# A change to a kernel

A Trainium2 kernel in Tile for eight cores. Each change is traced through the code before it is run; then its result is given, and at the end why.

## The inputs

From the reference program:

~~~python
D_MODEL = 2048
BATCH = 1
SEQ = 512
DEPTH = 1
CHUNK = 64
WINDOW = 128
WIN_CHUNKS = WINDOW // CHUNK
HEAD_DIM = 64
ATTN_WIDTH = D_MODEL // 2
N_Q_HEADS = ATTN_WIDTH // HEAD_DIM
N_KV_HEADS = 2
Q_PER_KV = N_Q_HEADS // N_KV_HEADS
KV_WIDTH = N_KV_HEADS * HEAD_DIM
POOL_WIDTH = D_MODEL - ATTN_WIDTH
POOL_WINDOWS = (2, 4, 8, 16)
N_POOL_GROUPS = len(POOL_WINDOWS)
POOL_GROUP = POOL_WIDTH // N_POOL_GROUPS
MIX_WIDTH = ATTN_WIDTH + POOL_WIDTH
MIX_IN = ATTN_WIDTH + 2 * KV_WIDTH + POOL_WIDTH
N_MEM = 256
X_HEADS = 4
X_HEAD_DIM = 128
X_WIDTH = X_HEADS * X_HEAD_DIM
N_GROUPS = 4
EXPERTS_PER_GROUP = 8
N_EXPERTS = N_GROUPS * EXPERTS_PER_GROUP
TOP_K = 2
D_FF_EXPERT = D_MODEL // 4
MOE_BLOCK = 128
EPS = 1e-6
NEG_INF = -1e30
kernel_name = "hybrid_swa_pool_memxattn_hmoe"
~~~

The reference program's inputs, by name, type and shape, before any split over the cores:

~~~text
x: bfloat16 [1, 512, 2048]
mem: bfloat16 [1, 256, 2048]
mix_norm_g: bfloat16 [1, 2048]
w_in: bfloat16 [1, 2048, 2304]
q_norm_g: bfloat16 [1, 64]
k_norm_g: bfloat16 [1, 64]
sink_logits: bfloat16 [1, 16]
pool_w: bfloat16 [1, 4, 256, 256]
pool_scale: bfloat16 [1, 1024]
w_out: bfloat16 [1, 2048, 2048]
xattn_norm_g: bfloat16 [1, 2048]
mem_norm_g: bfloat16 [1, 2048]
xq_w: bfloat16 [1, 2048, 512]
xkv_w: bfloat16 [1, 2048, 1024]
xq_norm_g: bfloat16 [1, 128]
xk_norm_g: bfloat16 [1, 128]
xo_w: bfloat16 [1, 512, 2048]
ffn_norm_g: bfloat16 [1, 2048]
router_group_w: bfloat16 [1, 2048, 4]
router_group_b: bfloat16 [1, 4]
router_expert_w: bfloat16 [1, 4, 2048, 8]
router_expert_b: bfloat16 [1, 4, 8]
expert_w_gate: bfloat16 [1, 32, 2048, 512]
expert_w_up: bfloat16 [1, 32, 2048, 512]
expert_w_down: bfloat16 [1, 32, 512, 2048]
~~~

## The kernel

This version passes the check below. Parts that the changes do not touch are left out, as marked.

~~~python
import concourse.bass as bass
import concourse.tile as tile
from concourse import mybir
from concourse.libnrt import PhysicalAddress, get_dma_mask_from_physical, logical_to_physical_core_id
_N_CORES = 8
BF = mybir.dt.bfloat16
F32 = mybir.dt.float32
F16 = mybir.dt.float16
U32 = mybir.dt.uint32
I32 = mybir.dt.int32
ALU = mybir.AluOpType
ACTF = mybir.ActivationFunctionType
AX = mybir.AxisListType
GROUPS = [list(range(8))]
EPS = 1e-6
_DBG = None
def bc(ap, d, n):
    a = ap.unsqueeze(d)
    sh = list(a.shape)
    sh[d] = n
    return a.broadcast_to(sh)
def dbg(name, ap):
    if _DBG is not None:
        _DBG(name, ap)
def input_shard_spec():
    return {}
def kernel(tc, ins, outs):
    nc = tc.nc
    out = outs[0]
    with tc.sbuf_pool(name="const", bufs=1) as cp, tc.sbuf_pool(name="big", bufs=9) as bigp, \
            tc.psum_pool(name="pacc", bufs=4) as pacc, tc.psum_pool(name="pmm", bufs=4) as pmm, \
            tc.tile_pool(name="dram", bufs=1, space=bass.MemoryType.DRAM) as dp:
        _body(tc, nc, ins, out, cp, bigp, pacc, pmm, dp)
def _body(tc, nc, ins, out, cp, bigp, pacc, pmm, dp):
    V, S, G, T = nc.vector, nc.scalar, nc.gpsimd, nc.tensor
    pid = nc.partition_id()
    order_dep = mybir.DependencyInfo(mybir.DependencyClass.NoSync, mybir.DependencyReason.DATA)
    sync_dep = mybir.DependencyInfo(mybir.DependencyClass.Sync, mybir.DependencyReason.DATA)
    def order(later, earlier):
        tc.add_manual_dep(later.ins, earlier.ins.name, order_dep, reason="queue order")
        return later
    def big(shape, dt, name):
        return bigp.tile(shape, dt, name=name, tag="big")
# ... lines 44 to 52 left out
    gmr = wp.tile([32, 128], BF, name="gmr")
    nc.scalar.dma_start(out=gmr[0:16, :], in_=ins["mix_norm_g"][0].rearrange("(k p) -> k p", p=128))
    nc.scalar.dma_start(out=gmr[16:32, :], in_=ins["mem_norm_g"][0].rearrange("(k p) -> k p", p=128))
    psr = wp.tile([8, 128], BF, name="psr")
    nc.scalar.dma_start(out=psr[:], in_=ins["pool_scale"][0].rearrange("(k p) -> k p", p=128))
    w_in = ins["w_in"][0].rearrange("(k p) n -> p k n", p=128)
    kvh = pid // 4
    last_a = None
    def load_a(dst, src):
        nonlocal last_a
        d = nc.sync.dma_start(out=dst, in_=src)
        if last_a is not None:
            order(d, last_a)
        last_a = d
    for b in range(2):
# ... lines 68 to 70 left out
        for c in (2 * b, 2 * b + 1):
            ks = slice(c * 4, c * 4 + 4)
            load_a(wA[:, ks, 0:128], w_in[:, ks, bass.ds(pid * 128, 128)])
            load_a(wA[:, ks, 128:192], w_in[:, ks, bass.ds(kvh * 64 + 1024, 64)])
            load_a(wA[:, ks, 192:256], w_in[:, ks, bass.ds(kvh * 64 + 1152, 64)])
            load_a(wA[:, ks, 256:384], w_in[:, ks, bass.ds(pid * 128 + 1280, 128)])
    half = pid % 2
    hd = pid // 2
    memt, m32 = m1[:, 0:2048], m1[:, 4096:8192].bitcast(F32)
    m2 = big([128, 8192], BF, "m2")
# ... lines 81 to 88 left out
    def bcrow(src, n, name, pool=None):
        t = (pool or wp).tile([128, n], BF, name=name)
        load_a(t[:], bc(src, 0, 128))
        return t
# ... lines 93 to 98 left out
    def paced(ahead, dst, src, after=None):
        d = nc.sync.dma_start(out=dst, in_=src)
        if len(stream) >= ahead:
            tc.add_manual_dep(d.ins, stream[-ahead].ins.name, sync_dep, reason="pace the weight stream")
        if after is not None:
            tc.add_manual_dep(d.ins, after.ins.name, sync_dep, reason="leave the DMA engines to the send")
        stream.append(d)
    def load(dst, src, pieces, n, after=None, ahead=4):
        m = n // pieces
        for i in range(pieces):
            paced(ahead, dst[:, i * m:(i + 1) * m, :], src[:, i * m:(i + 1) * m, :], after)
    def load_cols(dst, src):
        for k in range(4):
            for h in range(2):
                c = slice(h * 1024, (h + 1) * 1024)
                paced(4, dst[:, k, c], src[:, k, c])
# ... lines 115 to 124 left out
    xo_t = cp.tile([128, 1024], BF, name="xo_t")
    for hf in range(2):
        load_a(xo_t[hf * 64:(hf + 1) * 64, :], ins["x"][0][bass.ds(pid * 64, 64), hf * 1024:(hf + 1) * 1024])
    rw = cp.tile([128, 4, 36 * 4], BF, name="rw")
    rwt = [rw[:, :, 0:16].rearrange("p b (i e) -> p b i e", e=4)] + [rw[:, :, 16 + 32 * g:48 + 32 * g].rearrange("p b (i e) -> p b i e", e=8) for g in range(4)]
# ... lines 130 to 133 left out
    rb = cp.tile([64, 36], BF, name="rb")
# ... lines 135 to 138 left out
    ident = cp.tile([128, 128], F32, name="ident")
    identb = cp.tile([128, 128], BF, name="identb")
    dji = cp.tile([128, 128], F32, name="dji")
    G.iota(dji[:], pattern=[[1, 128]], base=0, channel_multiplier=-1, allow_small_or_imprecise_dtypes=True)
    V.tensor_scalar(out=ident[:], in0=dji[:], scalar1=0.0, scalar2=None, op0=ALU.is_equal)
    idone = V.tensor_copy(out=identb[:], in_=ident[:])
    gm = cp.tile([128, 32], F32, name="gm")
    pg = pmm.tile([128, 32], BF, name="pg", tag="mm")
    T.transpose(pg[:], gmr[:], identb[0:32, 0:32])
    V.tensor_copy(out=gm[:], in_=pg[:])
    psc = cp.tile([128, 8], F32, name="psc")
    pg2 = pmm.tile([128, 8], BF, name="pg2", tag="mm")
    T.transpose(pg2[:], psr[:], identb[0:8, 0:8])
    V.tensor_copy(out=psc[:], in_=pg2[:])
    mhalf = cp.tile([128, 8], F32, name="mhalf")
    G.memset(mhalf[:], -0.5)
    def rsq(dst, src, n):
        V.tensor_scalar(out=dst, in0=src, scalar1=1.0 / n, scalar2=EPS, op0=ALU.mult, op1=ALU.add)
        G.tensor_tensor(out=dst, in0=dst, in1=mhalf[:, 0:dst.shape[1]], op=ALU.pow)
    scj = wp.tile([128, 2048], BF, name="scj")
    oneb = wp.tile([1, 64], BF, name="oneb")
    G.memset(oneb[:], 1.0)
    xng = cp.tile([128, 1024], BF, name="xng")
    fng = cp.tile([128, 1024], BF, name="fng")
    ssx = cp.tile([128, 4], F32, name="ssx")
    ssm = cp.tile([128, 1], F32, name="ssm")
    acc = [pacc.tile([128, 512], F32, name=f"accA{t}", tag="acc") for t in range(4)]
    xhl = [None] * 16
    turned = [None] * 16
    def prep(k):
        ptr = pmm.tile([128, 512], BF, name="ptr", tag="mm")
        for t in range(4):
            T.transpose(ptr[:, t * 128:(t + 1) * 128], xt[:, t, k * 128:(k + 1) * 128], identb[:])
        xh = rp.tile([128, 512], BF, name="xh", tag="xh", bufs=4)
        xl = rp.tile([128, 512], BF, name="xl", tag="xl", bufs=4)
        S.activation(out=xh[:], in_=ptr[:], func=ACTF.Copy, scale=gm[:, k:k + 1])
        turned[k] = V.scalar_tensor_tensor(out=xl[:], in0=ptr[:], scalar=gm[:, k:k + 1], in1=xh[:], op0=ALU.mult, op1=ALU.subtract)
        xhl[k] = (xh, xl)
    def mem_turn(j):
        pm = pmm.tile([128, 8, 128], BF, name="pm", tag="mm")
        for i in range(8):
            T.transpose(pm[:, i, :], memt[:, (j * 8 + i) * 128:(j * 8 + i + 1) * 128], identb[:])
        mv = m32[:, j * 1024:(j + 1) * 1024].rearrange("p (k c) -> p k c", c=128)
        V.tensor_tensor(out=mv, in0=pm[:], in1=bc(gm[:, 16 + j * 8:24 + j * 8], 2, 128), op=ALU.mult)
        S.copy(out=mTh[:, j * 8:j * 8 + 8, :], in_=mv)
        G.tensor_tensor(out=mTl[:, j * 8:j * 8 + 8, :], in0=mv, in1=mTh[:, j * 8:j * 8 + 8, :], op=ALU.subtract)
    def gain_row(q, n):
        gt = (xng, fng)[q]
        pgr = pmm.tile([128, 512], F32, name="pgr", tag="mm")
        for hf in range(2):
            T.matmul(pgr[hf * 64:(hf + 1) * 64, :], lhsT=oneb[:], rhs=grow[q][:, hf * 1024 + n * 512:hf * 1024 + (n + 1) * 512], start=True, stop=True)
        (S.copy if n else V.tensor_copy)(out=gt[:, n * 512:(n + 1) * 512], in_=pgr[:])
    prep(0)
    prep(1)
# ... lines 193 to 207 left out
    rx = cp.tile([128, 4], F32, name="rx")
    rsq(rx[:], ssx[:], 2048)
    rsq(ssm[:], ssm[:], 2048)
    jhalf = cp.tile([128, 128], F32, name="jhalf")
    tmpc = wp.tile([128, 128], F32, name="tmpc")
    V.tensor_tensor(out=tmpc[:], in0=dji[:], in1=dji[:], op=ALU.mult)
    V.tensor_scalar(out=jhalf[:], in0=tmpc[:], scalar1=4096.0, scalar2=None, op0=ALU.is_equal)
    V.tensor_tensor(out=jhalf[:], in0=jhalf[:], in1=ident[:], op=ALU.add)
    gk2 = wp.tile([128, 64], F32, name="gk2")
    order(V.scalar_tensor_tensor(out=gk2[:], in0=qg[:], scalar=0.125, in1=kg[:], op0=ALU.mult, op1=ALU.mult), turned[13])
    xg2 = wp.tile([128, 128], F32, name="xg2")
    order(V.tensor_tensor(out=xg2[:], in0=xkg[:], in1=xqg[:], op=ALU.mult), turned[13])
    tbl = wp.tile([128, 8], F32, name="tbl")
    for i in range(4):
        G.memset(tbl[:, 2 * i:2 * i + 2], float(2 ** (i + 1)))
    nslt = wp.tile([128, 16], F32, name="nslt")
    for i in range(16):
        G.memset(nslt[:, i:i + 1], -float(2.0 ** (-(i + 1) / 2.0)))
    wv = wp.tile([128, 1], F32, name="wv")
    V.tensor_copy(out=wv[:], in_=tbl[:, bass.ds(pid, 1)])
    tkv = wp.tile([128, 2, 8], F32, name="tkv")
    G.memset(tkv[:], 0.0)
    G.memset(tkv[:, 0, 0:4], 1.0)
    G.memset(tkv[:, 1, 4:8], 1.0)
    isk = wp.tile([128, 1], F32, name="isk")
    V.tensor_copy(out=isk[:], in_=tkv[:, 0, bass.ds(pid, 1)])
    isv = wp.tile([128, 1], F32, name="isv")
    V.tensor_copy(out=isv[:], in_=tkv[:, 1, bass.ds(pid, 1)])
    nsl = wp.tile([128, 2], F32, name="nsl")
    V.tensor_copy(out=nsl[:], in_=nslt[:, bass.ds(pid * 2, 2)])
    sink2 = wp.tile([128, 2], F32, name="sink2")
    order(V.tensor_copy(out=sink2[:], in_=sinkb[:, bass.ds(pid * 2, 2)]), turned[13])
    nsink = wp.tile([128, 2], F32, name="nsink")
    V.tensor_scalar(out=nsink[:], in0=sink2[:], scalar1=-1.0, scalar2=None, op0=ALU.mult)
    jrow = wp.tile([128, 128], F32, name="jrow", tag="jd")
    G.iota(jrow[:], pattern=[[1, 128]], base=1, channel_multiplier=0, allow_small_or_imprecise_dtypes=True)
    invc = wp.tile([128, 128], F32, name="invc")
    V.tensor_scalar(out=invc[:], in0=jrow[:], scalar1=wv[:, 0:1], scalar2=None, op0=ALU.min)
    V.reciprocal(out=invc[:], in_=invc[:])
    invw = wp.tile([128, 1], F32, name="invw")
    V.reciprocal(out=invw[:], in_=wv[:])
    ge0 = wp.tile([128, 128], F32, name="ge0")
    V.tensor_scalar(out=ge0[:], in0=dji[:], scalar1=0.0, scalar2=None, op0=ALU.is_ge)
    win = wp.tile([128, 128], F32, name="win")
    V.scalar_tensor_tensor(out=win[:], in0=dji[:], scalar=wv[:, 0:1], in1=ge0[:], op0=ALU.is_lt, op1=ALU.mult)
    bd0 = wp.tile([128, 128], F32, name="bd0")
    V.tensor_tensor(out=bd0[:], in0=win[:], in1=invc[:], op=ALU.mult)
    V.tensor_tensor(out=bd0[:], in0=bd0[:], in1=ident[:], op=ALU.subtract)
    bd = wp.tile([128, 128], F32, name="bd")
    V.scalar_tensor_tensor(out=bd[:], in0=win[:], scalar=invw[:, 0:1], in1=ident[:], op0=ALU.mult, op1=ALU.subtract)
    bcm = wp.tile([128, 128], F32, name="bcm")
    V.tensor_scalar(out=tmpc[:], in0=dji[:], scalar1=128.0, scalar2=None, op0=ALU.add)
    V.tensor_scalar(out=bcm[:], in0=tmpc[:], scalar1=wv[:, 0:1], scalar2=invw[:, 0:1], op0=ALU.is_lt, op1=ALU.mult)
    dist = wp.tile([128, 128], F32, name="dist", tag="jd")
    V.tensor_scalar(out=dist[:], in0=dji[:], scalar1=-1.0, scalar2=None, op0=ALU.mult)
    V.tensor_tensor(out=dist[:], in0=dist[:], in1=dji[:], op=ALU.max)
    V.tensor_scalar(out=dist[0:64, 64:128], in0=dji[0:64, 64:128], scalar1=-1.0, scalar2=128.0, op0=ALU.mult, op1=ALU.add)
    bias = wp.tile([128, 2, 2, 128], F32, name="bias")
    for h in range(2):
# ... lines 267 to 269 left out
    prj = wp.tile([128, 4, 384], F32, name="prj")
    for t in range(4):
        if t % 2 == 0:
            S.activation(out=prj[:, t, :], in_=acc[t][:, 0:384], func=ACTF.Copy, scale=rx[:, t:t + 1])
        else:
            V.tensor_scalar(out=prj[:, t, :], in0=acc[t][:, 0:384], scalar1=rx[:, t:t + 1], scalar2=None, op0=ALU.mult)
    dpx = cp.tile([128, 8, 2, 64], BF, name="dpx")
    pd = pmm.tile([128, 512], F32, name="pd", tag="mm")
    for t in range(4):
        T.matmul(pd[:, t * 128:(t + 1) * 128], lhsT=prj[:, t, 256:384], rhs=(bd0 if t == 0 else bd)[:], start=True, stop=(t == 0))
        if t > 0:
            T.matmul(pd[:, t * 128:(t + 1) * 128], lhsT=prj[:, t - 1, 256:384], rhs=bcm[:], start=False, stop=True)
    pdv = pd[:].rearrange("p (s t) -> p s t", t=64)
    S.copy(out=dpx[:, :, 0, :], in_=pdv)
    V.tensor_tensor(out=dpx[:, :, 1, :], in0=pdv, in1=dpx[:, :, 0, :], op=ALU.subtract)
    with tc.collective(replica_groups=GROUPS, shared_outs=[adx], sems=1) as cc:
        inc = cc.remote_dma_broadcast_einops(adx, dpx[:].rearrange("p s c t -> p s (c t)"), remote_sem=cc.sems[0],
                                             rearrange="R p S c -> S p R c")
        cc.wait_inc(cc.sems[0], inc, acquire=[adx])
    load_cols(wo[1], w_out[:, 4:8, :])
    s6 = wp.tile([128, 4, 3], F32, name="s6")
    qT = wp.tile([128, 512], F32, name="qT")
    kT = wp.tile([128, 512], F32, name="kT")
    pqT = pmm.tile([128, 512], F32, name="pqT", tag="mm")
    pkT = pmm.tile([128, 512], F32, name="pkT", tag="mm")
    kn = wp.tile([128, 4, 2, 64], F32, name="kn")
    for b in range(2):
        ts = slice(2 * b, 2 * b + 2)
        sq = rp.tile([128, 2, 3, 64], F32, name="sqk", tag="sqk", bufs=1)
        Pq = prj[:, ts, 0:192].rearrange("p t (h d) -> p t h d", d=64)
        for hh in (slice(2, 3), slice(0, 2)):
            V.tensor_tensor(out=sq[:, :, hh], in0=Pq[:, :, hh], in1=Pq[:, :, hh], op=ALU.mult)
            V.tensor_reduce(out=s6[:, ts, hh], in_=sq[:, :, hh], axis=AX.X, op=ALU.add)
            V.tensor_scalar(out=s6[:, ts, hh], in0=s6[:, ts, hh], scalar1=1.0 / 64, scalar2=EPS, op0=ALU.mult, op1=ALU.add)
            n = hh.stop - hh.start
            G.tensor_tensor(out=s6[:, ts, hh], in0=s6[:, ts, hh], in1=mhalf[:, 0:2 * n].rearrange("p (t h) -> p t h", h=n), op=ALU.pow)
# ... lines 306 to 311 left out
        S.copy(out=qT[:, cs], in_=pqT[:, cs])
        S.copy(out=kT[:, cs], in_=pkT[:, cs])
    vmix = wp.tile([128, 4, 64], F32, name="vmix")
# ... lines 315 to 317 left out
    apx = cp.tile([128, 8, 2, 64], BF, name="apx")
    pkv = pacc.tile([128, 512], F32, name="pkv", tag="acc")
# ... lines 320 to 322 left out
    py = pacc.tile([128, 8, 64], F32, name="py", tag="acc")
# ... lines 324 to 329 left out
    yf = wp.tile([128, 8, 64], F32, name="yf")
    yhl = cp.tile([128, 2, 8, 64], BF, name="yhl")
    V.tensor_tensor(out=yf[:], in0=py[:], in1=bc(psc, 2, 64), op=ALU.mult)
    V.tensor_copy(out=yhl[:, 0], in_=yf[:])
    ylast = V.tensor_tensor(out=yhl[:, 1], in0=yf[:], in1=yhl[:, 0], op=ALU.subtract)
    scs = []
    for h in range(2):
        hs = slice(h * 64, h * 64 + 64)
        sp = pmm.tile([128, 4, 128], F32, name="sp", tag="mm")
        sc = scj[:, h * 1024:(h + 1) * 1024].bitcast(F32).rearrange("p (t c) -> p t c", c=128)
        for t in range(4):
            c0 = t * 128
            T.matmul(sp[64:128, t, :], lhsT=qT[hs, c0 + 64:c0 + 128], rhs=kT[hs, c0:c0 + 128], start=True, stop=True)
            T.matmul(sp[0:64, t, 0:64], lhsT=qT[hs, c0:c0 + 64], rhs=kT[hs, c0:c0 + 64], start=True, stop=True)
            p0 = c0 - 64 if t > 0 else 0
            T.matmul(sp[0:64, t, 64:128], lhsT=qT[hs, c0:c0 + 64], rhs=kT[hs, p0:p0 + 64], start=True, stop=True)
            V.scalar_tensor_tensor(out=sc[:, t, :], in0=sp[:, t, :], scalar=s6[:, t, h:h + 1], in1=bias[:, 1 if t else 0, h, :],
                                   op0=ALU.mult, op1=ALU.add)
        nmx = wp.tile([128, 4], F32, name=f"nmx{h}")
        V.tensor_reduce(out=nmx[:], in_=sc, axis=AX.X, op=ALU.max)
        V.tensor_scalar(out=nmx[:], in0=nmx[:], scalar1=-1.0, scalar2=nsink[:, h:h + 1], op0=ALU.mult, op1=ALU.min)
        es = wp.tile([128, 4], F32, name=f"es{h}")
        den = wp.tile([128, 4], F32, name=f"den{h}")
        for t in range(4):
            S.activation(out=sc[:, t, :], in_=sc[:, t, :], func=ACTF.Exp, bias=nmx[:, t:t + 1], accum_out=den[:, t:t + 1])
        S.activation(out=es[:], in_=nmx[:], func=ACTF.Exp, bias=sink2[:, h:h + 1])
        order(V.tensor_tensor(out=den[:], in0=den[:], in1=es[:], op=ALU.add), ylast)
        V.reciprocal(out=den[:], in_=den[:])
        V.tensor_tensor(out=sc, in0=sc, in1=bc(den[:], 2, 128), op=ALU.mult)
        scs.append(sc)
    prTs = []
    for h in range(2):
        ptp = pmm.tile([128, 4, 128], F32, name="ptp", tag="mm")
        for t in range(4):
            tr = T.transpose(ptp[:, t, :], scs[h][:, t, :], ident[:])
            if h == 0 and t == 0:
                tc.add_manual_dep(tr.ins, last_py.ins.name, order_dep, reason="pooled channels first")
        prT = wp.tile([128, 4, 128], F32, name=f"prT{h}")
        S.copy(out=prT[:, 0:2], in_=ptp[:, 0:2])
        V.tensor_copy(out=prT[:, 2:4], in_=ptp[:, 2:4])
        prTs.append(prT)
    pos_ = [pmm.tile([128, 256], F32, name=f"po{b}", tag="mm") for b in range(2)]
# ... lines 372 to 379 left out
        S.copy(out=apx[:, 4 * b:4 * b + 4, 0, :], in_=pov)
        V.tensor_tensor(out=apx[:, 4 * b:4 * b + 4, 1, :], in0=pov, in1=apx[:, 4 * b:4 * b + 4, 0, :], op=ALU.subtract)
    dbg("apx", apx[:])
    with tc.collective(replica_groups=GROUPS, shared_outs=[arx], sems=1) as cc:
        inc = cc.remote_dma_broadcast_einops(arx, apx[:].rearrange("p s c t -> p s (c t)"), remote_sem=cc.sems[0],
                                             rearrange="R p S c -> S p R c")
        cc.wait_inc(cc.sems[0], inc, acquire=[arx])
    kraw = wp.tile([128, 2, 128], F32, name="kraw")
    S.activation(out=kraw[:], in_=pkv[:, 0:256].rearrange("p (h d) -> p h d", d=128), func=ACTF.Copy, scale=ssm[:, 0:1])
    sk = cp.tile([128, 2], F32, name="sk")
    kj = rp.tile([128, 2, 128], F32, name="kj", tag="sqk", bufs=1)
    V.tensor_tensor(out=kj[:], in0=kraw[:], in1=kraw[:], op=ALU.mult)
    V.tensor_reduce(out=sk[:], in_=kj[:], axis=AX.X, op=ALU.add)
    rsq(sk[:], sk[:], 128)
    kv2 = wp.tile([128, 2, 128], F32, name="kv2")
    pkt = pmm.tile([128, 2, 128], F32, name="pkt", tag="mm")
    for h in range(2):
        V.scalar_tensor_tensor(out=kj[:, h], in0=kraw[:, h], scalar=sk[:, h:h + 1], in1=xg2[:], op0=ALU.mult, op1=ALU.mult)
        T.transpose(pkt[:, h], kj[:, h], ident[:])
    S.activation(out=kv2[:], in_=pkt[:], func=ACTF.Copy, scale=isk[:, 0:1])
    V.scalar_tensor_tensor(out=kv2[:], in0=kraw[:], scalar=isv[:, 0:1], in1=kv2[:], op0=ALU.mult, op1=ALU.add)
    with tc.collective(replica_groups=GROUPS, shared_outs=[kvx], sems=1) as cc:
        inc = cc.remote_dma_broadcast_einops(kvx, kv2[:].rearrange("p a b -> p (a b)"), remote_sem=cc.sems[0],
                                             repeat="R p c -> S p R c")
        cc.wait_inc(cc.sems[0], inc, acquire=[kvx])
    es1.close()
    es2 = ExitStack()
# ... lines 407 to 412 left out
    ew = [[None] * 3 for _ in range(4)]
    mine = {key: ins[key][0, bass.ds(pid * 4, 4)] for key in ("expert_w_gate", "expert_w_up", "expert_w_down")}
    EK = (("expert_w_gate", 16), ("expert_w_up", 16), ("expert_w_down", 4))
    def load_expert(e, q, after=None, ahead=4):
        key, nk = EK[q]
        w = big([128, nk, 8192 // nk], BF, f"ew{e}_{q}")
        load(w, mine[key][e].rearrange("(k p) n -> p k n", p=128), 8, nk, after, ahead)
        ew[e][q] = w
    def load_down(es, lo=0, hi=8, after=None, ahead=4):
        for e in es:
            if lo == 0:
                ew[e][2] = big([128, 4, 2048], BF, f"ew{e}_2")
        for j in range(lo, hi):
            e = es[j % 2]
            n = (0, 2, 1, 3)[j // 2]
            c = slice(n * 512, (n + 1) * 512)
            for k in (0, 2):
                paced(ahead, ew[e][2][:, k:k + 2, c], mine["expert_w_down"][e].rearrange("(k p) n -> p k n", p=128)[:, k:k + 2, c], after)
    load_expert(0, 0)
    load_expert(1, 0)
    po2 = [pacc.tile([128, 512], F32, name=f"po2{n}", tag="acc") for n in range(2)]
    def wout(n, k):
        first = None
        for i in range(2):
            st = arx[:, k, i * 64:(i + 1) * 64] if k < 8 else yhl[:, i, k - 8, :]
            for hf in range(2):
                mm = T.matmul(po2[n][hf * 64:(hf + 1) * 64, :], lhsT=st,
                              rhs=wo[k // 4][:, k % 4, hf * 1024 + n * 512:hf * 1024 + (n + 1) * 512],
                              start=(k == 8 and i == 0), stop=(k == 7 and i == 1))
                first = first or mm
        return first
# ... lines 444 to 450 left out
    class Norm:
        def __init__(self, pfx, grow, strided=False):
            self.strided = strided
            self.grow, self.pfx = grow, pfx
            self.ss = cp.tile([128, 2], F32, name=pfx + "ss")
            self.hT = wp.tile([128, 2, 8, 2, 64], BF, name=pfx + "hT", tag="c4a")
            self.xg = wp.tile([128, 1024], F32, name=pfx + "xg", tag="c4b")
        def part(self, x, n):
            c = slice(n * 512, (n + 1) * 512)
            self.mul = V.tensor_tensor(out=self.xg[:, c], in0=x[:, c], in1=self.grow[:, c], op=ALU.mult)
            junk = wp.tile([128, 512], BF, name="junk", tag="junk")
            pt = pmm.tile([128, 4, 128], F32, name="pt", tag="mm")
            for i in range(4):
                j = n * 4 + i
                src = self.xg[:, c].rearrange("p (q i) -> p i q", i=4)[:, i, :] if self.strided else self.xg[:, j * 128:(j + 1) * 128]
                self.turned = T.transpose(pt[:, i, :], src, ident[:])
            ptv = pt[:].rearrange("p j c -> p (j c)")
# ... lines 468 to 472 left out
        def rstd(self):
            pss = pmm.tile([128, 1], F32, name="pss", tag="mm")
            for n in range(2):
                T.matmul(pss[:], lhsT=jhalf[:], rhs=self.ss[:, n:n + 1], start=(n == 0), stop=(n == 1))
            r = cp.tile([128, 1], F32, name=self.pfx + "r")
            rsq(r[:], pss[:], 2048)
            return r
    KORD = [hf * 8 + j for n in range(2) for hf in range(2) for j in range(n * 4, n * 4 + 4)]
    x1 = wp.tile([128, 1024], F32, name="x1", tag="c4c")
    n1 = Norm("n1", xng)
    for n in range(2):
        c = slice(n * 512, (n + 1) * 512)
        if n:
            for k in range(4, 8):
                order(wout(1, k), n1.turned)
        ad = V.tensor_tensor(out=x1[:, c], in0=po2[n][:], in1=xo_t[:, c], op=ALU.add)
        if n:
            order(ad, n1.mul)
# ... lines 491 to 493 left out
    rwk = cp.tile([128, 4, 4, 36], BF, name="rwk")
    for q, wq in enumerate(rwt):
        lo = 0 if q == 0 else 8 * q - 4
        G.tensor_copy(out=rwk[:, :, :, lo:lo + (8 if q else 4)], in_=wq)
    pq = pacc.tile([128, 512], F32, name="pq", tag="acc")
    for k in KORD:
# ... lines 500 to 508 left out
    qx = wp.tile([128, 2, 128], F32, name="qx")
    S.activation(out=qx[:], in_=pq[:, 0:256].rearrange("p (j d) -> p j d", d=128), func=ACTF.Copy, scale=r1[:, 0:1])
    pqt = pmm.tile([128, 2, 128], F32, name="pqt", tag="mm")
    for j in range(2):
        T.transpose(pqt[:, j, :], qx[:, j, :], ident[:])
    qxT = wp.tile([128, 2, 128], F32, name="qxT")
    S.copy(out=qxT[:], in_=pqt[:])
    qsq = wp.tile([128, 2, 128], F32, name="qsq", tag="c1a")
    V.tensor_tensor(out=qsq[:], in0=qx[:], in1=qx[:], op=ALU.mult)
    sx = cp.tile([128, 2], F32, name="sx")
    V.tensor_reduce(out=sx[:], in_=qsq[:], axis=AX.X, op=ALU.add)
    rsq(sx[:], sx[:], 128)
    XS = 128.0 ** -0.5
    V.tensor_scalar(out=sx[:], in0=sx[:], scalar1=XS, scalar2=None, op0=ALU.mult)
    kvr = kvx.rearrange("p r (h c) -> p r h c", h=2)
    psc2 = pmm.tile([128, 2, 256], F32, name="psc2", tag="mm")
# ... lines 525 to 529 left out
    mx2 = cp.tile([128, 2], F32, name="mx2")
    V.tensor_reduce(out=mx2[:], in_=psc2[:], axis=AX.X, op=ALU.max)
    V.scalar_tensor_tensor(out=mx2[:], in0=mx2[:], scalar=-1.0, in1=sx[:], op0=ALU.mult, op1=ALU.mult)
    pr2 = wp.tile([128, 2, 256], F32, name="pr2", tag="c2a")
    dn2 = cp.tile([128, 2], F32, name="dn2")
    for j in range(2):
        S.activation(out=pr2[:, j, :], in_=psc2[:, j, :], func=ACTF.Exp, bias=mx2[:, j:j + 1], scale=sx[:, j:j + 1], accum_out=dn2[:, j:j + 1])
    V.reciprocal(out=dn2[:], in_=dn2[:])
    ppt = pmm.tile([128, 4, 128], F32, name="ppt", tag="mm")
# ... lines 539 to 541 left out
    p2T = wp.tile([128, 4, 128], F32, name="p2T", tag="c2b")
    S.copy(out=p2T[:, 0:2], in_=ppt[:, 0:2])
    V.tensor_copy(out=p2T[:, 2:4], in_=ppt[:, 2:4])
    pov2 = pmm.tile([128, 2, 128], F32, name="pov2", tag="mm")
    ox = wp.tile([128, 2, 128], F32, name="ox", tag="c1a")
# ... lines 547 to 551 left out
        S.activation(out=ox[:, j], in_=pov2[:, j], func=ACTF.Copy, scale=dn2[:, j:j + 1])
    pox = pmm.tile([128, 2, 128], F32, name="pox", tag="mm")
    for j in range(2):
        T.transpose(pox[:, j, :], ox[:, j, :], ident[:])
    oT = wp.tile([128, 2, 2, 128], BF, name="oT")
    S.copy(out=oT[:, 0], in_=pox[:])
    V.tensor_tensor(out=oT[:, 1], in0=pox[:], in1=oT[:, 0], op=ALU.subtract)
    px = [pacc.tile([128, 512], F32, name=f"px{n}", tag="acc") for n in range(2)]
# ... lines 560 to 566 left out
    x2 = wp.tile([128, 1024], F32, name="x2")
    n2 = Norm("n2", fng, strided=True)
    for n in range(2):
        c = slice(n * 512, (n + 1) * 512)
        V.tensor_tensor(out=x2[:, c], in0=px[n][:], in1=x1[:, c], op=ALU.add)
        n2.part(x2, n)
    r2 = n2.rstd()
    dbg("x2", x2[:])
    pl = pmm.tile([64, 36], F32, name="pl", tag="mm")
    for k in KORD:
        hf, j = k // 8, k % 8
        for i in range(2):
            T.matmul(pl[:], lhsT=n2.hT[:, i, j, hf, :], rhs=rwk[:, hf * 2 + j // 4, j % 4, :], start=(k == KORD[0] and i == 0), stop=(k == KORD[-1] and i == 1))
    gl8 = cp.tile([64, 8], F32, name="gl8")
    V.memset(gl8[:], -3e38)
    V.scalar_tensor_tensor(out=gl8[:, 0:4], in0=pl[:, 0:4], scalar=r2[0:64, 0:1], in1=rb[:, 0:4], op0=ALU.mult, op1=ALU.add)
    lg = wp.tile([64, 36], F32, name="lg")
    V.scalar_tensor_tensor(out=lg[:], in0=pl[:], scalar=r2[0:64, 0:1], in1=rb[:], op0=ALU.mult, op1=ALU.add)
    dbg("lg", lg[:])
    h2b = wp.tile([128, 1024], BF, name="h2b")
    for n in range(2):
        S.activation(out=h2b[:, n * 512:(n + 1) * 512], in_=n2.xg[:, n * 512:(n + 1) * 512], func=ACTF.Copy, scale=r2[:, 0:1])
    hrows = dp.tile([512, 2048], BF, name="hrows")
    gall = wp.tile([64, 8, 64], F16, name="gall")
    hr = hrows[:].rearrange("(r t) (h n c) -> n r h t c", t=64, h=2, n=2)
    gather = tc.collective(replica_groups=GROUPS, shared_outs=[hrows[:], gall[:]], sems=3)
    cc = gather.__enter__()
    def send_rows(n):
        return cc.remote_dma_broadcast_einops(hr[n], h2b[:, n * 512:(n + 1) * 512], remote_sem=cc.sems[n],
                                              repeat="R (h t) c -> S R h t c", sizes=dict(h=2, t=64))
    inc0 = send_rows(0)
    io8 = cp.tile([64, 8], F32, name="io8")
    G.iota(io8[:], pattern=[[1, 8]], base=0, channel_multiplier=0, allow_small_or_imprecise_dtypes=True)
    gm8 = cp.tile([64, 8], F32, name="gm8")
    V.max(out=gm8[:], in_=gl8[:])
    gi8 = cp.tile([64, 8], U32, name="gi8")
    V.max_index(out=gi8[:], in_max=gm8[:], in_values=gl8[:])
    gi = cp.tile([64, 1], F32, name="gi")
    V.tensor_copy(out=gi[:], in_=gi8[:, 0:1])
    ngm = cp.tile([64, 1], F32, name="ngm")
    V.tensor_scalar(out=ngm[:], in0=gm8[:, 0:1], scalar1=-1.0, scalar2=None, op0=ALU.mult)
    ge = cp.tile([64, 4], F32, name="ge")
    gs = cp.tile([64, 1], F32, name="gs")
    S.activation(out=ge[:], in_=lg[:, 0:4], func=ACTF.Exp, bias=ngm[:], accum_out=gs[:])
    oh4 = cp.tile([64, 4], F32, name="oh4")
    V.tensor_scalar(out=oh4[:], in0=io8[:, 0:4], scalar1=gi[:, 0:1], scalar2=None, op0=ALU.is_equal)
    em = cp.tile([64, 4, 8], F32, name="em")
    V.tensor_tensor(out=em[:], in0=lg[:, 4:36].rearrange("p (g e) -> p g e", e=8), in1=bc(oh4[:], 2, 8), op=ALU.mult)
    el = cp.tile([64, 8], F32, name="el")
    V.tensor_reduce(out=el[:], in_=em[:].rearrange("p g e -> p e g"), axis=AX.X, op=ALU.add)
    e8 = cp.tile([64, 8], F32, name="e8")
    V.max(out=e8[:], in_=el[:])
    ei8 = cp.tile([64, 8], U32, name="ei8")
    V.max_index(out=ei8[:], in_max=e8[:], in_values=el[:])
    ei = cp.tile([64, 2], F32, name="ei")
    V.tensor_copy(out=ei[:], in_=ei8[:, 0:2])
    dv = cp.tile([64, 1], F32, name="dv")
    V.tensor_tensor(out=dv[:], in0=e8[:, 1:2], in1=e8[:, 0:1], op=ALU.subtract)
    S.activation(out=dv[:], in_=dv[:], func=ACTF.Exp)
    w1 = cp.tile([64, 2], F32, name="w1")
    V.scalar_tensor_tensor(out=w1[:, 0:1], in0=dv[:], scalar=1.0, in1=gs[:], op0=ALU.add, op1=ALU.mult)
    V.reciprocal(out=w1[:, 0:1], in_=w1[:, 0:1])
    V.tensor_tensor(out=w1[:, 1:2], in0=w1[:, 0:1], in1=dv[:], op=ALU.mult)
    g8 = cp.tile([64, 2, 8], F32, name="g8")
    m8 = cp.tile([64, 2, 8], F32, name="m8")
    for j in range(2):
        V.tensor_scalar(out=g8[:, j, :], in0=io8[:], scalar1=ei[:, j:j + 1], scalar2=w1[:, j:j + 1], op0=ALU.is_equal, op1=ALU.mult)
        V.tensor_scalar(out=m8[:, j, :], in0=io8[:], scalar1=ei[:, j:j + 1], scalar2=None, op0=ALU.is_equal)
    V.tensor_tensor(out=g8[:, 0, :], in0=g8[:, 0, :], in1=g8[:, 1, :], op=ALU.add)
    V.tensor_tensor(out=m8[:, 0, :], in0=m8[:, 0, :], in1=m8[:, 1, :], op=ALU.add)
    gsend = wp.tile([64, 2, 4, 8], F16, name="gsend")
    for q, src in enumerate((m8, g8)):
        V.tensor_tensor(out=gsend[:, q], in0=bc(src[:, 0, :], 1, 4), in1=bc(oh4[:], 2, 8), op=ALU.mult)
    dbg("gsend", gsend[:])
    inc2 = cc.remote_dma_broadcast_einops(gall[:], gsend[:].rearrange("p a g e -> p (a g e)"), remote_sem=cc.sems[2],
                                          repeat="R p c -> S p R c")
    inc1 = send_rows(1)
    cc.wait_inc(cc.sems[2], inc2, acquire=[gall[:]])
    cc.wait_inc(cc.sems[0], inc0, acquire=[hrows[:]])
    cc.wait_inc(cc.sems[1], inc1, acquire=[hrows[:]])
    gather.__exit__(None, None, None)
    ml = cp.tile([64, 8, 4], F16, name="ml")
    V.tensor_copy(out=ml[:], in_=gall[:, :, bass.ds(pid * 4, 4)])
    trg = cp.tile([64, 8, 5], F16, name="trg")
    tid = cp.tile([64, 8], F32, name="tid")
    G.iota(tid[:], pattern=[[64, 8]], base=1, channel_multiplier=1, allow_small_or_imprecise_dtypes=True)
    S.copy(out=trg[:, :, 0], in_=tid[:])
    S.copy(out=trg[:, :, 1:5], in_=gall[:, :, bass.ds(pid * 4 + 32, 4)])
    ustr = cp.tile([64, 64], F16, name="ustr")
    V.tensor_scalar(out=ustr[:], in0=dji[0:64, 0:64], scalar1=0.0, scalar2=None, op0=ALU.is_gt)
    ones = cp.tile([64, 128], F16, name="ones")
    V.memset(ones[:], 1.0)
    ppos = pmm.tile([64, 8, 4], F32, name="ppos", tag="mm")
    T.matmul(ppos[:].rearrange("p r e -> p (r e)"), lhsT=ustr[:], rhs=ml[:].rearrange("p r e -> p (r e)"), start=True, stop=False)
    for r in range(7):
        T.matmul(ppos[:, r + 1:8, :], lhsT=ones[:, 0:64], rhs=bc(ml[:, r, :], 1, 7 - r), start=False, stop=(r == 6))
    pcnt = pmm.tile([64, 32], F32, name="pcnt", tag="mm")
    for r in range(8):
        T.matmul(pcnt[:], lhsT=ones[:, 0:64], rhs=gall[:, r, 0:32], start=(r == 0), stop=(r == 7))
    cmax = cp.tile([64, 1], F32, name="cmax")
    pos0 = cp.tile([64, 8, 4], F32, name="pos0")
    V.tensor_scalar(out=pos0[:], in0=ml[:], scalar1=-4096.0, scalar2=4096.0, op0=ALU.mult, op1=ALU.add)
    pos = cp.tile([64, 8, 4], F16, name="pos")
    V.tensor_tensor(out=pos[:], in0=pos0[:], in1=ppos[:], op=ALU.add)
    io64f = wp.tile([64, 64], F32, name="io64f")
    G.iota(io64f[:], pattern=[[1, 64]], base=0, channel_multiplier=0, allow_small_or_imprecise_dtypes=True)
    io64 = cp.tile([64, 64], F16, name="io64")
    V.tensor_copy(out=io64[:], in_=io64f[:])
    itok = cp.tile([128, 512], F32, name="itok")
    G.iota(itok[:], pattern=[[1, 512]], base=0, channel_multiplier=0, allow_small_or_imprecise_dtypes=True)
    V.tensor_reduce(out=cmax[:], in_=pcnt[:], axis=AX.X, op=ALU.max)
    cmaxi = cp.tile([64, 1], I32, name="cmaxi")
    V.tensor_copy(out=cmaxi[:], in_=cmax[:])
    class Pair:
        pass
    def slots(pr_, pos_ap):
        oh = wp.tile([64, 8, 2, 64], F16, name="oh", tag=f"oh{pr_}")
        e2 = slice(pr_ * 2, pr_ * 2 + 2)
        for b in range(2):
            V.tensor_tensor(out=oh[:, b * 4:b * 4 + 4], in0=bc(pos_ap[:, b * 4:b * 4 + 4, e2], 3, 64),
                            in1=bc(bc(io64[:], 1, 2), 1, 4), op=ALU.is_equal)
        pst = pmm.tile([128, 5], F32, name="pst", tag="mm")
        for r in range(8):
            T.matmul(pst[:], lhsT=oh[:, r].rearrange("p e s -> p (e s)"), rhs=trg[:, r, :], start=(r == 0), stop=(r == 7))
        p = Pair()
        p.sl = rp.tile([128, 3], F32, name="sl", tag=f"sl{pr_}")
        ix = rp.tile([128, 1], U32, name="ix", tag=f"ix{pr_}")
        V.tensor_scalar(out=ix[:], in0=pst[:, 0:1], scalar1=-1.0, scalar2=0.0, op0=ALU.add, op1=ALU.max)
        p.xs = wp.tile([128, 2048], BF, name="xs", tag=("c4c", "c4b")[pr_])
        p.got = G.indirect_dma_start(out=p.xs[:], out_offset=None, in_=hrows[:], in_offset=bass.IndirectOffsetOnAxis(ap=ix[:, 0:1], axis=0))
        V.tensor_scalar(out=p.sl[:, 0:1], in0=pst[:, 0:1], scalar1=-1.0, scalar2=None, op0=ALU.add)
        for q in range(2):
            S.copy(out=p.sl[q * 64:(q + 1) * 64, 2:3], in_=pst[q * 64:(q + 1) * 64, 1 + pr_ * 2 + q:2 + pr_ * 2 + q])
        return p
    def sel_of(p, pr_):
        p.sel = rp.tile([128, 512], BF, name="sel", tag=f"sel{pr_}")
        V.tensor_scalar(out=p.sel[:], in0=itok[:], scalar1=p.sl[:, 0:1], scalar2=None, op0=ALU.is_equal)
    def turn(p, pr_):
        p.xsT = wp.tile([128, 16, 128], BF, name="xsT", tag=("c4a", "c4d")[pr_])
        for b in range(2):
            pt = pmm.tile([128, 8, 128], BF, name="pt", tag="mm")
            for i in range(8):
                k = b * 8 + i
                T.transpose(pt[:, i, :], p.xs[:, k * 128:(k + 1) * 128], identb[:])
            if b == 0:
                S.copy(out=p.xsT[:, 0:8, :], in_=pt[:])
            else:
                V.tensor_copy(out=p.xsT[:, 8:16, :], in_=pt[:])
    def ffn(p, pr_, after_gate=None, after_up=None):
        w = ew
        pgu = [pacc.tile([128, 512], F32, name=f"pgu{q}", tag="acc") for q in range(2)]
        sg = rp.tile([128, 512], F32, name="sg", tag="c2a")
        ab = rp.tile([128, 512], BF, name="ab", tag="ab")
        aT = rp.tile([128, 4, 128], BF, name="aT", tag="aT")
        def proj(q, c):
            for k in range(16):
                for e in range(2):
                    T.matmul(pgu[q][e * 64:(e + 1) * 64, c], lhsT=p.xsT[:, k, e * 64:(e + 1) * 64],
                             rhs=w[pr_ * 2 + e][q][:, k, c], start=(k == 0), stop=(k == 15))
        proj(0, slice(0, 512))
        S.activation(out=sg[:], in_=pgu[0][:], func=ACTF.Silu)
        if after_gate:
            after_gate()
        for b in range(2):
            c = slice(b * 256, (b + 1) * 256)
            proj(1, c)
            V.tensor_tensor(out=ab[:, c], in0=sg[:, c], in1=pgu[1][:, c], op=ALU.mult)
        if after_up:
            after_up()
        for b in range(2):
            pat = pmm.tile([128, 2, 128], BF, name="pat", tag="mm")
            for i in range(2):
                T.transpose(pat[:, i, :], ab[:, (b * 2 + i) * 128:(b * 2 + i + 1) * 128], identb[:])
            S.copy(out=aT[:, b * 2:b * 2 + 2, :], in_=pat[:])
        p.y = wp.tile([128, 2048], BF, name="y", tag=("c4c", "c4b")[pr_])
        for n in (0, 2, 1, 3):
            pyy = pacc.tile([128, 512], F32, name="pyy", tag="acc")
            for k in range(4):
                for e in range(2):
                    T.matmul(pyy[e * 64:(e + 1) * 64, :], lhsT=aT[:, k, e * 64:(e + 1) * 64],
                             rhs=w[pr_ * 2 + e][2][:, k, n * 512:(n + 1) * 512], start=(k == 0), stop=(k == 3))
            if n < 2:
                S.activation(out=p.y[:, n * 512:(n + 1) * 512], in_=pyy[:], func=ACTF.Copy, scale=p.sl[:, 2:3])
            else:
                V.tensor_scalar(out=p.y[:, n * 512:(n + 1) * 512], in0=pyy[:], scalar1=p.sl[:, 2:3], scalar2=None, op0=ALU.mult)
    pairs = [slots(0, pos[:]), slots(1, pos[:])]
    load_expert(3, 0)
    load_expert(2, 1)
    turn(pairs[0], 0)
    sel_of(pairs[0], 0)
    sel_of(pairs[1], 1)
    ffn(pairs[0], 0, after_gate=lambda: load_expert(3, 1), after_up=lambda: (load_down((2, 3)), turn(pairs[1], 1)))
    ffn(pairs[1], 1)
    NQ, CQ = 4, 256
    partb = big([128, NQ, 8, CQ], BF, "part")
    rcvb = big([128, NQ, 8, CQ], BF, "rcv")
    fallb = big([128, NQ, 8, CQ], BF, "fall")
    ov = out[0].rearrange("(r t) (h c) -> h t r c", t=64, h=2)
    def combine(n):
        for s in range(0, 8, 2):
            pc = pacc.tile([128, 2, CQ], F32, name="pc", tag="acc")
            for i in range(2):
                for pr_ in range(2):
                    for hf in range(2):
                        T.matmul(pc[hf * 64:(hf + 1) * 64, i, :], lhsT=pairs[pr_].sel[:, (s + i) * 64:(s + i + 1) * 64],
                                 rhs=pairs[pr_].y[:, hf * 1024 + n * CQ:hf * 1024 + (n + 1) * CQ], start=(pr_ == 0), stop=(pr_ == 1))
            if s % 4 == 0:
                S.copy(out=partb[:, n, s:s + 2, :], in_=pc[:])
            else:
                V.tensor_copy(out=partb[:, n, s:s + 2, :], in_=pc[:])
        inc = cc.remote_dma_broadcast_einops(rcvb[:, n], partb[:, n], remote_sem=cc.sems[n], rearrange="R p S c -> S p R c")
        cc.wait_inc(cc.sems[n], inc, acquire=[rcvb[:, n]])
    def finish(n):
        pr = pacc.tile([128, CQ], F32, name="pr", tag="acc")
        for r in range(8):
            T.matmul(pr[:], lhsT=identb[:], rhs=rcvb[:, n, r, :], start=(r == 0), stop=(r == 7))
        fin = fallb[:, n, 0, :]
        V.tensor_tensor(out=fin, in0=pr[:], in1=x2[:, n * CQ:(n + 1) * CQ], op=ALU.add)
        for arm in tc.SwitchCoreId([mybir.EngineType.Pool]):
            rank, node = arm.logical % 8, arm.node_id_4
            phys = [logical_to_physical_core_id(arm.logical - rank + r, node) for r in range(8)]
            home = PhysicalAddress.from_phys(phys[0], node)
            masks = [get_dma_mask_from_physical(p, phys[0]) for p in phys]
            if rank:
                cc.remote_dma(fallb[:, n, rank, :], fin, remote_sem=cc.sems[NQ + n],
                              pid=home.pnc, routing_id=home.rid, dma_engine_mask=masks[rank])
            else:
                cc.wait_entry_barrier(synchronizes=[])
                cc.wait_inc(cc.sems[NQ + n], sum(bin(m).count("1") for m in masks[1:]), acquire=[fallb[:, n, 1:8, :]])
    cc_ = tc.collective(replica_groups=GROUPS, shared_outs=[rcvb[:], fallb[:]], sems=2 * NQ)
    cc = cc_.__enter__()
    for n in range(3):
        combine(n)
    most = nc.values_load(cmaxi[0:1, 0:1], min_val=0, max_val=512)
    with tc.If(most > 64):
        dup = wp.tile([64, 2, 2, 64], F16, name="dup", tag="oh0")
        for q in range(2):
            V.tensor_scalar(out=dup[:, 0, q, :], in0=dji[0:64, 0:64], scalar1=0.0, scalar2=None, op0=ALU.is_gt)
            V.tensor_scalar(out=dup[:, 1, q, :], in0=dji[0:64, 0:64], scalar1=0.0, scalar2=None, op0=ALU.is_equal)
        before = wp.tile([64, 8, 32], F16, name="before", tag="oh1")
        rank = wp.tile([64, 8], F32, name="rank")
        G.iota(rank[:], pattern=[[1, 8]], base=0, channel_multiplier=0, allow_small_or_imprecise_dtypes=True)
        rk = wp.tile([64, 1], F32, name="rk")
        V.tensor_copy(out=rk[:], in_=rank[:, bass.ds(pid, 1)])
        V.tensor_scalar(out=rank[:], in0=rank[:], scalar1=rk[:, 0:1], scalar2=None, op0=ALU.is_lt)
        V.tensor_tensor(out=before[:], in0=gall[:, :, 0:32], in1=bc(rank[:], 2, 32), op=ALU.mult)
        gown = gsend[:].rearrange("p a g e -> p (a g e)")
        pov_ = pmm.tile([128, 2, 64], F32, name="pov_", tag="mm")
        T.matmul(pov_[:, 0, :], lhsT=dup[:, 1].rearrange("p q t -> p (q t)"), rhs=gown, start=True, stop=True)
        T.matmul(pov_[:, 1, 0:32], lhsT=dup[:, 0].rearrange("p q t -> p (q t)"), rhs=gown[:, 0:32], start=True, stop=False)
        for r in range(8):
            T.matmul(pov_[:, 1, 0:32], lhsT=ones[:], rhs=before[:, r, :], start=False, stop=(r == 7))
        over = wp.tile([128, 32], F32, name="over")
        V.tensor_scalar(out=over[:], in0=pov_[:, 1, 0:32], scalar1=63.5, scalar2=None, op0=ALU.is_gt)
        V.tensor_tensor(out=over[:], in0=over[:], in1=pov_[:, 0, 32:64], op=ALU.mult)
        hTs = wp.tile([128, 8, 2, 64], BF, name="hTs", tag="c4a")
        for b in range(2):
            pth = pmm.tile([128, 4, 128], BF, name="pth", tag="mm")
            for i in range(4):
                T.transpose(pth[:, i, :], h2b[:, (b * 4 + i) * 128:(b * 4 + i + 1) * 128], identb[:])
            V.tensor_copy(out=hTs[:, b * 4:b * 4 + 4].rearrange("p j h t -> p (j h t)"), in_=pth[:].rearrange("p j c -> p (j c)"))
        with tc.For_i(0, 32, 1) as ei_:
            wts = []
            for q, (key, nk) in enumerate(EK):
                w = big([128, nk, 8192 // nk], BF, f"ow{q}")
                nc.sync.dma_start(out=w[:], in_=ins[key][0, bass.ds(ei_, 1)].rearrange("o (k p) n -> p (o k) n", p=128))
                wts.append(w)
            pgo = [pacc.tile([64, 512], F32, name=f"pgo{q}", tag="acc") for q in range(2)]
            for q in range(2):
                for k in range(16):
                    T.matmul(pgo[q][:], lhsT=hTs[:, k % 8, k // 8, :], rhs=wts[q][:, k, :], start=(k == 0), stop=(k == 15))
            so = wp.tile([64, 512], F32, name="so", tag="c2a")
            S.activation(out=so[:], in_=pgo[0][:], func=ACTF.Silu)
            ao = rp.tile([64, 512], BF, name="ao", tag="ab")
            V.tensor_tensor(out=ao[:], in0=so[:], in1=pgo[1][:], op=ALU.mult)
            pto = pmm.tile([128, 4, 64], BF, name="pto", tag="mm")
            for i in range(4):
                T.transpose(pto[:, i, :], ao[:, i * 128:(i + 1) * 128], identb[0:64, 0:64])
            aoT = rp.tile([128, 4, 64], BF, name="aoT", tag="aT")
            V.tensor_copy(out=aoT[:], in_=pto[:])
            go = wp.tile([128, 1], F32, name="go", tag="go")
            V.tensor_copy(out=go[:], in_=over[:, bass.ds(ei_, 1)])
            for n in range(2):
                pyo = pacc.tile([128, 512], F32, name="pyo", tag="acc")
                for k in range(4):
                    for hf in range(2):
                        T.matmul(pyo[hf * 64:(hf + 1) * 64, :], lhsT=aoT[:, k, :],
                                 rhs=wts[2][:, k, hf * 1024 + n * 512:hf * 1024 + (n + 1) * 512], start=(k == 0), stop=(k == 3))
                c = slice(n * 512, (n + 1) * 512)
                V.scalar_tensor_tensor(out=x2[:, c], in0=pyo[:], scalar=go[:, 0:1], in1=x2[:, c], op0=ALU.mult, op1=ALU.add)
    finish(0)
    combine(3)
    for n in range(1, NQ):
        finish(n)
    cc_.__exit__(None, None, None)
    with tc.If(pid == 0):
        for n in range(NQ):
            for hf in range(2):
                (nc.sync if hf else nc.scalar).dma_start(out=ov[hf][:, :, n * CQ:(n + 1) * CQ], in_=fallb[hf * 64:(hf + 1) * 64, n, :, :])
    es2.close()
~~~

## The check

Each version is built for the chip and then run in the instruction-level simulator with its race detector on. The run must end, and the outputs must be finite and agree with the reference within bounds. A version can fail by a data race, a semaphore race, a deadlock, NaN or inf, wrong values, a read of memory that it has not written, or a refusal by the build. The simulator fills memory that was never written with NaN and refuses most reads of bytes that still belong to an earlier tile. Tile gives a tile its slot at its first write; tiles of one tag take their slots in the order in which the code first writes them, while other ready work may be reordered; a deadlock over slots is found when the kernel is built.

## Change 1, to the kernel above

~~~diff
--- before.py
+++ after.py
@@ -774,25 +774,33 @@
                 S.copy(out=partb[:, n, s:s + 2, :], in_=pc[:])
             else:
                 V.tensor_copy(out=partb[:, n, s:s + 2, :], in_=pc[:])
-        inc = cc.remote_dma_broadcast_einops(rcvb[:, n], partb[:, n], remote_sem=cc.sems[n], rearrange="R p S c -> S p R c")
-        cc.wait_inc(cc.sems[n], inc, acquire=[rcvb[:, n]])
+        cc.wait_inc(cc.sems[n], 16, acquire=[rcvb[:, n]])
     def finish(n):
         pr = pacc.tile([128, CQ], F32, name="pr", tag="acc")
         for r in range(8):
             T.matmul(pr[:], lhsT=identb[:], rhs=rcvb[:, n, r, :], start=(r == 0), stop=(r == 7))
-        fin = fallb[:, n, 0, :]
-        V.tensor_tensor(out=fin, in0=pr[:], in1=x2[:, n * CQ:(n + 1) * CQ], op=ALU.add)
+        V.tensor_tensor(out=fallb[:, n, 0, :], in0=pr[:], in1=x2[:, n * CQ:(n + 1) * CQ], op=ALU.add)
+    def exchange():
         for arm in tc.SwitchCoreId([mybir.EngineType.Pool]):
             rank, node = arm.logical % 8, arm.node_id_4
             phys = [logical_to_physical_core_id(arm.logical - rank + r, node) for r in range(8)]
             home = PhysicalAddress.from_phys(phys[0], node)
             masks = [get_dma_mask_from_physical(p, phys[0]) for p in phys]
-            if rank:
-                cc.remote_dma(fallb[:, n, rank, :], fin, remote_sem=cc.sems[NQ + n],
-                              pid=home.pnc, routing_id=home.rid, dma_engine_mask=masks[rank])
-            else:
-                cc.wait_entry_barrier(synchronizes=[])
-                cc.wait_inc(cc.sems[NQ + n], sum(bin(m).count("1") for m in masks[1:]), acquire=[fallb[:, n, 1:8, :]])
+            def turn_in(n):
+                inc = cc.remote_dma_broadcast_einops(rcvb[:, n], partb[:, n], remote_sem=cc.sems[n], rearrange="R p S c -> S p R c")
+                assert inc == 16
+            def hand_in(n):
+                if rank:
+                    cc.remote_dma(fallb[:, n, rank, :], fallb[:, n, 0, :], remote_sem=cc.sems[NQ + n],
+                                  pid=home.pnc, routing_id=home.rid, dma_engine_mask=masks[rank])
+                else:
+                    cc.wait_inc(cc.sems[NQ + n], sum(bin(m).count("1") for m in masks[1:]), acquire=[fallb[:, n, 1:8, :]])
+            for n in range(3):
+                turn_in(n)
+            hand_in(0)
+            turn_in(3)
+            for n in range(1, NQ):
+                hand_in(n)
     cc_ = tc.collective(replica_groups=GROUPS, shared_outs=[rcvb[:], fallb[:]], sems=2 * NQ)
     cc = cc_.__enter__()
     for n in range(3):
@@ -858,6 +866,7 @@
     combine(3)
     for n in range(1, NQ):
         finish(n)
+    exchange()
     cc_.__exit__(None, None, None)
     with tc.If(pid == 0):
         for n in range(NQ):
~~~

### Trace

1. The diff, hunk by hunk.
 - In `combine(n)`, the send `cc.remote_dma_broadcast_einops(rcvb[:, n], partb[:, n], ...)` goes. The wait stays as `cc.wait_inc(cc.sems[n], 16, acquire=[rcvb[:, n]])`, with a literal 16.
 - In `finish(n)`, the sum still goes to `fallb[:, n, 0, :]`, without the name `fin`. The core switch leaves the function.
 - A new `exchange()` holds one `tc.SwitchCoreId([mybir.EngineType.Pool])`. Each arm runs `turn_in(0..2)`, `hand_in(0)`, `turn_in(3)`, `hand_in(1..3)`.
 - `cc.wait_entry_barrier(synchronizes=[])` goes from rank 0's arm.
 - `exchange()` is called once, after `finish(3)` and before `cc_.__exit__`.
 - No shape, pool tag, PSUM tile or semaphore count alters: `sems=2 * NQ` gives 8, of which 0..3 serve the column quarters and 4..7 the hand-in.

2. Names and bytes. `turn_in` reads `partb[:, n]`, filled by four copies in `combine(n)`: s = 0, 2, 4, 6, two rank blocks of 256 columns each, so all 8 blocks are written. All four quarters are combined before `exchange()`. `hand_in(n)` reads `fallb[:, n, 0, :]`, written by the add in `finish(n)`. `partb`, `rcvb` and `cc` are bound when `exchange()` runs. `rank` inside it is a local of the function, and the tile called `rank` in the overflow block is another variable. Nothing unwritten is named by the sends themselves.

3. The literal 16. Formerly the waited value was the returned `inc`; now `assert inc == 16` compares them while the kernel is built. Does the broadcast return 16? The body of that call is not printed, and the Trainium skill does not say what a broadcast returns. The DMA page's completion total of 16 per DMA agrees with the literal without proving it. If the count differs, the assertion stops the build. This remains a possibility, with no printed line making it likely.

4. The removed entry barrier. Formerly rank 0's arm had no send, and it called `wait_entry_barrier` explicitly. Now every arm, rank 0's included, starts with `turn_in(0)`, a send of the same collective. Whether such a send carries the entry wait is not printed. What is visible is that the old `combine` called the broadcast with no explicit barrier before it, so the call takes its own readiness from the collective. It leaves no concrete fault to follow.

5. Who executes the waits? In the passing code rank 0's `cc.wait_inc(cc.sems[NQ + n], ...)` stands inside an arm whose switch names only the Pool engine, and the remote DMA of the other ranks stands there as well. So both kinds of call can run on Pool. The wait in `combine` is the same method with no engine argument, so Pool is the engine the printed code points to. The Trainium skill's DMA page adds that DMA engines do not wait on semaphores: a wait is carried out on an issuing sequencer before dispatch. Hence a wait placed on Pool holds back later sends from Pool.

6. First trip by hand, sems[0].
 - `combine(0)`: four `pc` tiles, copies to `partb[:, 0]`, then `wait_inc(cc.sems[0], 16)`. The value of sems[0] on each core is 0, because no send to it has been issued.
 - `combine(1)` and `combine(2)` do likewise: no send of this collective to sems[1] or sems[2] has been issued.
 - The only instructions of this collective that raise sems[0..3] are the broadcasts in `turn_in`, all inside `exchange()`, traced after `finish(3)`.
 - All 8 cores run this same code, so no core sends before it meets its own wait.
 With the waits on Pool, each core's Pool stands at `sems[0] >= 16`, value 0, and its `turn_in(0)` is behind it in the same stream.

7. Could the scheduler move the sends ahead of the waits? Ready work may be reordered, so the case must be followed. `turn_in(0)` by itself reads only `partb[:, 0]`. It is, however, in a switch arm, which is control flow; for conditional blocks the contents are scheduled as a discrete unit and are not interleaved with outside instructions. The unit contains `hand_in(0)`, `hand_in(1)`, `hand_in(2)` and `hand_in(3)`, whose sources are `fallb[:, n, 0, :]`. Therefore it follows `finish(0)` to `finish(3)`.
 The chain for n = 3: `hand_in(3)` needs the add, the add needs `pr`, `pr`'s matmuls read `rcvb[:, 3, r, :]`, those need the acquire by `wait_inc(cc.sems[3], 16)`, and that needs `turn_in(3)` on all cores, which is inside the unit. Moving the unit earlier as a whole cannot break this loop.

8. Could the waits belong to the consumers instead, on TensorE, with dependencies inside the arm honoured one by one? Then, if no send had to wait for the `rcvb` reads traced before it, Pool could send 0, 1, 2, TensorE would pass `finish(0)`, `hand_in(0)` would go, then `turn_in(3)`, and so on. The order inside `exchange()` matches exactly this hope. Two things at least must hold for it: the wait must be off Pool, against step 5, and the unit must begin before its own later inputs exist, against step 7. Nothing printed supplies either one. For rank 0 the arms hold no `fallb[:, n, 0, :]` reader, yet ranks 1..7 have it, and rank 0's sems[0] needs all senders, so it stops with them.

9. Would a race come before the stop? The `rcvb` reads in `finish` are traced before the writes of `turn_in`. Where the waits do hold, the matmuls do not start, so no unfilled `rcvb` bytes are read. The PE accumulation into `pr` uses one group of 8 matmuls with `start` at r = 0, which is unchanged. Each of sems[0..3] is raised by one set of sends, and each of sems[4..7] by one set of hand-ins, so no second increment meets a wait.

10. Remaining places. Operands of the broadcast and of the remote DMA are SBUF tiles as before. The final store reads `fallb` after `cc_.__exit__`, and rank 0's four hand-in waits still cover blocks 1..7. The overflow block keeps its place; it does not supply any increment.

11. Weighing. The forecast is a deadlock: every core waits for 16 on sems[0] before the code that sends, and even with that wait elsewhere the switch as one unit needs `finish(3)`, which needs a send inside it. The build may find the cycle or the simulator may stop; both belong to the same class. The assertion on `inc` and a refusal of a send in an arm are lesser possibilities; a pass would need the unseen behaviour of step 8.

Verdict before the run: it deadlocks (chance of passing: 14 in 100).

### Result

The version deadlocked.

~~~text
concourse.bass_interp.DeadlockException: Deadlock detected!
 Core 2 deadlocked waiting for Sem111 (DVE_88), sem=202 is_ge 208 in instruction I-21491
 Core 2 deadlocked waiting for Sem120 (PE_88), sem=1141 is_ge 1149 in instruction I-12095
~~~

## Trying a fix

Step 7 holds in part. Core 2's DVE_88 lacks 208 - 202 = 6: four `finish` adds plus `combine(3)`'s two copies, which the switch (likely I-21491) awaits. PE_88 lacks 1149 - 1141 = 8: `finish(0)`'s matmuls, for its add (likely I-12095). The broadcasts must leave the switch.

~~~diff
--- before.py
+++ after.py
@@ -775,4 +775,6 @@
             else:
                 V.tensor_copy(out=partb[:, n, s:s + 2, :], in_=pc[:])
+        inc = cc.remote_dma_broadcast_einops(rcvb[:, n], partb[:, n], remote_sem=cc.sems[n], rearrange="R p S c -> S p R c")
+        assert inc == 16
         cc.wait_inc(cc.sems[n], 16, acquire=[rcvb[:, n]])
     def finish(n):
@@ -787,7 +789,4 @@
             home = PhysicalAddress.from_phys(phys[0], node)
             masks = [get_dma_mask_from_physical(p, phys[0]) for p in phys]
-            def turn_in(n):
-                inc = cc.remote_dma_broadcast_einops(rcvb[:, n], partb[:, n], remote_sem=cc.sems[n], rearrange="R p S c -> S p R c")
-                assert inc == 16
             def hand_in(n):
                 if rank:
@@ -795,10 +794,7 @@
                                   pid=home.pnc, routing_id=home.rid, dma_engine_mask=masks[rank])
                 else:
+                    cc.wait_entry_barrier(synchronizes=[])
                     cc.wait_inc(cc.sems[NQ + n], sum(bin(m).count("1") for m in masks[1:]), acquire=[fallb[:, n, 1:8, :]])
-            for n in range(3):
-                turn_in(n)
-            hand_in(0)
-            turn_in(3)
-            for n in range(1, NQ):
+            for n in range(NQ):
                 hand_in(n)
     cc_ = tc.collective(replica_groups=GROUPS, shared_outs=[rcvb[:], fallb[:]], sems=2 * NQ)
~~~

Each broadcast now needs only its own `partb` quarter and precedes the `finish` that reads its `rcvb`, so all four adds can complete before the single switch starts. Rank 0's arm again has no send, so its entry barrier returns, as in the passing kernel. The risk is four such barriers, or four announced hand-in counts, meeting in one arm instead of four switches. The assertion of 16 already passed the build. Chance of passing: 85 in 100.

The patched version passed the check.

The run confirms that the circle is gone once the broadcasts stand in `combine`, though it was not run on a chip. The patch cures the fault. It gives up the broadcasts inside the core switch but keeps one switch for the four hand-ins. The restored entry barrier was not tested alone and is not proven necessary.

## Why change 1 failed

Here these reads are the matmuls of `finish`, which need `rcvb` filled, and only the broadcasts in the same switch fill `rcvb`. It comes from the code and the message together. Before the change each broadcast stood in `combine`, outside any switch and ahead of the reads in `finish`, and each switch waited only for its own quarter's add.

The simulator stopped on a built program. A chip's sequencers would wait on the same semaphores, so it would hang there too (not run).

The trace in hindsight. Step 7 reached part of the real cause, but step 11 named it second, behind the wait of step 6.

False: step 5, "Pool is the engine the printed code points to": `wait_inc` executes nothing by default and holds no engine. Step 6, "each core's Pool stands at `sems[0] >= 16`", as a wait of its own in front of `turn_in(0)`: the declared count holds the later accesses to `rcvb[:, 0]`, and the printed waits are on DVE_88 and PE_88. Step 8's two conditions were not enough: `turn_in(n)` also writes `rcvb[:, n]`, whose reads in `finish` are traced before it (step 9).

Recounted: 8 senders adding 2 give 16, and the program was built, so step 3's assertion held. Steps 3 and 4 rested on unseen call bodies. Whether the barrier dropped in step 4 was needed stays open: the failing version had sends in rank 0's arm, and the patched version has the barrier again with no send there.

To carry over. When a send is moved into a core switch, list everything ahead of it in the code that touches what it reads or writes, and check that none of it depends on data that this send or one behind it delivers.
